# A change to a kernel

A Trainium2 kernel in raw Bass. Each change is traced through the code before it is run; then its result is given, and at the end why.

## The inputs

From the reference program:

~~~python
D_MODEL = 1024
BATCH = 1
SEQ = 256
DEPTH = 1
SC_WIDTH = D_MODEL // 4
SC_GROUPS = 4
SC_KERNEL = 3
SB_HEAD_DIM = 64
SB_HEADS = (D_MODEL // 4) // SB_HEAD_DIM
SB_WIDTH = SB_HEADS * SB_HEAD_DIM
SB_BLOCK = 128
SSM_INNER = D_MODEL // 2
SSM_HEAD_DIM = 64
SSM_HEADS = SSM_INNER // SSM_HEAD_DIM
SSM_GROUPS = 2
SSM_STATE = 64
SSM_CONV = 4
SSM_CHUNK = 256
SSM_CONV_DIM = SSM_INNER + 2 * SSM_GROUPS * SSM_STATE
N_BRANCH = 3
FFN_HIDDEN = -(-8 * D_MODEL // (3 * 256)) * 256
NORM_EPS = 1e-6
N_MOD = 6
PROJ_SIZES = (SC_WIDTH, SC_WIDTH, SC_WIDTH,
              SB_WIDTH, SB_WIDTH, SB_WIDTH,
              SSM_INNER, SSM_CONV_DIM, SSM_HEADS,
              D_MODEL, D_MODEL, D_MODEL)
IN_PROJ = sum(PROJ_SIZES)
MIX_WIDTH = D_MODEL
ATTN_WIDTH = MIX_WIDTH // 2
POOL_WIDTH = MIX_WIDTH - ATTN_WIDTH
N_HEADS = 8
HEAD_DIM = ATTN_WIDTH // N_HEADS
DILATED_BRANCHES = ((128, 1), (512, 4), (2048, 16))
MAX_SPAN = 2048
Q_BLOCK = 128
POOL_WINDOWS = (2, 4, 8, 16)
def setup_inputs(seed=0):
    out = dict(first_inputs(seed))
    for name, value in second_inputs(seed + 1).items():
        if name != "x":
            out[name + "_2"] = value
    return out
def setup_inputs(seed=0):
    import zlib
    import numpy as np
    out = dict(_drawn_inputs(seed))
    spreads = {}
    factors = {'ssm_conv_b': 8.0,
     'ssm_d': 6.394,
     'ssm_norm_w': 4.662,
     'b_ada_2': 5.412,
     'norm1_g_2': 5.341,
     'pool_scale_2': 3.599,
     'norm2_g_2': 3.697}
    for name, (base, spread) in spreads.items():
        noise = np.random.default_rng([zlib.crc32(name.encode()), seed]).standard_normal(out[name].shape)
        drawn = base * np.exp(spread * noise) if base else spread * noise
        out[name] = __import__('jax').numpy.asarray(drawn.astype(out[name].dtype))
    for name, factor in factors.items():
        out[name] = (out[name] * factor).astype(out[name].dtype)
    return out
~~~

## The kernel

This version passes the check below. Parts that the changes do not touch are left out, as marked.

~~~python
from collections import deque
from contextlib import ExitStack
import numpy as np
import concourse.bass as bass
from concourse import mybir
ALU = mybir.AluOpType
ACT = mybir.ActivationFunctionType
F32 = mybir.dt.float32
F32R = mybir.dt.float32r
U32 = mybir.dt.uint32
X = mybir.AxisListType.X
P = 128
D = 1024
T = 256
NT = T // P
KC = D // P
UNIT = 2048
RING = 3
FB = 22
PAIRS = FB // 2
HEADS = 8
TOPK = 16
# ... lines 23 to 25 left out
EXPERTS_EACH = HEADS * NT * TOPK
# ... lines 27 to 29 left out
EPS = 1e-6
# ... lines 31 to 40 left out
AT = {name: n for n, name in enumerate(ORDER)}
# ... lines 42 to 44 left out
HALF = 3 * UNIT // 4
# ... lines 46 to 52 stand in the diff
_used = deque()
# ... lines 54 to 63 left out
SMALL = {}
# ... lines 65 to 75 left out
def build(nc, stream, mod_w, small, x, band, final_g, experts, out):
    with ExitStack() as ctx:
# ... lines 78 to 81 left out
        def sem(name):
            return ctx.enter_context(nc.semaphore(name))
# ... lines 84 to 86 left out
        def cut(t, at, *dims):
            n = int(np.prod(dims))
            v = t[:, at:at + n]
            if len(dims) == 2:
                return v.rearrange("p (a b) -> p a b", a=dims[0])
            if len(dims) == 3:
                return v.rearrange("p (a b c) -> p a b c", a=dims[0], b=dims[1])
            return v
# ... lines 95 to 98 left out
        areaA = sb("areaA", 8216)
        areaB = sb("areaB", 9728)
        sm = sb("small", SMALL_N)
        x_sb = sb("x_sb", NT * D)[:, :].rearrange("p (t d) -> p t d", t=NT)
        xn = sb("xn", NT * D)[:, :].rearrange("p (t d) -> p t d", t=NT)
        hT_flat = sb("hT", KC * T)
        hT = hT_flat[:, :].rearrange("p (k t) -> p k t", k=KC)
        mT_flat = sb("mT", KC * T)
        mT = mT_flat[:, :].rearrange("p (k t) -> p k t", k=KC)
        diag = sb("diag", D)
        gate_row = sb("gate_row", D)
        spare = sb("spare", UNIT)
        scale_row = [areaB[:, 8192:8704], areaB[:, 8704:9216]]
        shift_row = [areaB[:, 9216:9728], areaA[:, 0:512]]
        modT = sb("modT", 96)
        cols = sb("cols", 64)
        stat = sb("stat", 64)
        dtb = sb("dtb", 192)
# ... lines 117 to 122 stand in the diff
        slot = [cut(ring, s * UNIT, UNIT) for s in range(RING)]
# ... lines 124 to 126 left out
        query_w += [spare[:, :], cut(mod_ring, 0, UNIT), cut(mod_ring, UNIT, UNIT), sm[:, held_at:held_at + UNIT],
                    cut(areaA, 6144, UNIT)]
# ... lines 129 to 168 left out
        hT_h, hT_l = rounded("hT_h", "mT", 0, KC, T), rounded("hT_l", "hT", 0, KC, T)
# ... lines 170 to 203 left out
        unit_done = sem("unit_done")
# ... lines 205 to 210 stand in the diff
        diag_ready, row_mm, row_ready = sem("diag_ready"), sem("row_mm"), sem("row_ready")
# ... lines 212 to 223 left out
        res_done = sem("res_done")
# ... lines 225 to 227 left out
        hTh_act, hT_lo = sem("hTh_act"), sem("hT_lo")
# ... lines 229 to 244 left out
        mod_summed, mod_used, mod_read = sem("mod_summed"), sem("mod_used"), sem("mod_read")
# ... lines 246 to 254 left out
            def wait(self, back=0):
                self.eng.wait_ge(self.s, self.n - back)
# ... lines 257 to 315 left out
        def _(pe):
            mm = nc.tensor.matmul
            def arrived(kind, j):
                u = AT[kind, j]
                if kind == "wq" and j >= 3:
                    pe.wait_ge(query_in[j], 16)
                    return query_w[j]
                pe.wait_ge(w_in[u % RING], 16 * (u // RING + 1))
                return slot[u % RING]
# ... lines 325 to 335 left out
            def mod_units(*ms):
                for m in ms:
                    pe.wait_ge(mod_summed, m + 1)
                    if m in MOD_READS:
                        pe.wait_ge(mod_read, MOD_EARLY // 2 + MOD_READS.index(m))
                    elif m in (4, 6):
                        pe.wait_ge(mod_read, (1, 3)[m // 2 - 2])
                    mod_sum_over_partitions(m)
            def gemm_T(w, bank, rhs, new=None):
                for b in range(2):
                    for k in range(KC):
                        if new is not None and b == 0:
                            hT_chunk(new, k)
                        at = (b * KC + k) * P
# ... lines 350 to 360 left out
                return mm(o, lhs[0], rhs[0], start=False, stop=stop, **kw)
            hT_parts = (hT_h, hT_l)
            def gemm3_T(w, bank, new=None):
                for b in range(2):
                    for k in range(KC):
                        if new is not None and b == 0:
                            hT_chunk(new, k)
                        at = (b * KC + k) * P
                        last = mm3(ps[:, bank, b * T:(b + 1) * T], [v[:, at:at + P] for v in w],
# ... lines 370 to 378 left out
            def proj_T(kind, j):
                w = arrived(kind, j)
                gemm_T(w, bank_free(), hT).then_inc(unit_done, 1)
            def transposes(n):
                for t in range(NT):
                    pe.wait_ge(xn_ready, NT * n + t + 1)
                    for k in range(KC):
                        last = nc.tensor.transpose(ps[:, B3 + k // 2, (k % 2) * T + t * P:(k % 2) * T + (t + 1) * P],
                                                   xn[:, t, k * P:(k + 1) * P], c_("ident"))
                        if t == NT - 1 and k % 2:
                            last.then_inc(x_T, 1)
            def hT_chunk(n, k):
                m = 2 * (k // 4) + k % 2 + 1
                if n == 0:
                    pe.wait_ge(hT_act, k + 1)
                elif k // 2 % 2:
                    pe.wait_ge(hT_dve, 4 * (n - 1) + m)
                elif n in (1, 2):
                    pe.wait_ge(hT_lo, 4 * (n - 1) + m)
                else:
                    pe.wait_ge(hT_act, 4 * n + 4 + m)
            def broadcast_half(n, h):
                pe.wait_ge(diag_ready, n + 1)
                if 2 * n + h > 0:
                    pe.wait_ge(row_ready, 2 * n + h)
                mm(ps[:, BX, :], c_("ones"), diag[:, 512 * h:512 * h + 512], start=True, stop=True)\
                    .then_inc(row_mm, 1)
            def broadcast_row(n):
                for h in range(2):
                    broadcast_half(n, h)
            def wide(kind, j, lhs, late_first=False):
                w = arrived(kind, j)
                bank = B3 + 2 * (j // 2)
                for t in range(NT):
                    for k in range(4):
                        kk = 4 * (j % 2) + k
# ... lines 415 to 552 left out
            for j in range(4):
# ... lines 554 to 560 left out
                at = 0
                for n, (y, kc) in enumerate(((ya, 2), (yb, 2), (yc, 4))):
                    for b in range(2):
                        for k in range(kc):
                            last = mm(ps[:, banks[n], b * T:(b + 1) * T], w[:, at:at + P], y[:, k, :],
                                      start=(k == 0), stop=(k == kc - 1))
# ... lines 567 to 589 stand in the diff
            pe.wait_ge(hid_ready, 1)
            gate_up(2, 0)
# ... lines 592 to 597 stand in the diff
                    pe.wait_ge(lo_dve, 3 * i + (u0 - SPLIT0 + 1 - 6))
# ... lines 599 to 602 left out
                gemm3_T(w, 0).then_inc(unit_done, 1)
# ... lines 604 to 606 left out
                w = parts_of(1)
# ... lines 608 to 619 stand in the diff
                if j >= 2:
                    pe.wait_ge(evac, 23 + j - 1)
                gemm3_T(w, j % 2, 2 if j == 0 else None).then_inc(unit_done, 1)
            def token_major(kind, bank):
                for j in range(2):
                    w = parts(kind, j)
                    for t in range(NT):
                        for k in range(4):
                            kk = 4 * j + k
                            last = mm3(ps[:, bank + t, :], [v[:, kk, t * P:(t + 1) * P] for v in hT_parts],
                                       [v[:, 512 * k:512 * k + 512] for v in w], kk == 0, kk == KC - 1)
                    last.then_inc(unit_done, 1)
            token_major("v2", B3)
            def att_scores(b):
# ... lines 634 to 636 left out
                for n in range(4):
# ... lines 638 to 640 left out
                    mm(ps[:, B3 + n, 0:P], q[:, 0:P], k[:, 0:P], start=True, stop=True)
                    last = mm(ps[:, B3 + n, P:384], q[:, P:T], k[:, :], start=True, stop=True)
                last.then_inc(at_s, 1)
            flat = ps[:, :, :].rearrange("p b n -> p (b n)")
            def att_transposes(b):
# ... lines 646 to 652 stand in the diff
                    for m in range(3):
                        at = 384 * n + P * m
                        last = nc.tensor.transpose(flat[:, at:at + P], pnrm[:, n, P * m:P * m + P], c_("ident"))
                last.then_inc(at_T, 1)
            def att_values(b):
# ... lines 658 to 660 left out
                else:
                    pe.wait_ge(row_ready, 6)
                for n in range(4):
                    h = 4 * b + n
                    r = slice(64 * (h % 2), 64 * (h % 2) + 64)
                    o = ps[r, BX, (n // 2) * T:(n // 2) * T + T]
                    mm(o, v2[:, 0, 64 * h:64 * h + 64], pT[:, n, 0:T], start=True, stop=True)
                    last = mm(o[:, P:T], v2[:, 1, 64 * h:64 * h + 64], pT[:, n, T:384], start=False, stop=True,
# ... lines 669 to 675 stand in the diff
            att_scores(1)
# ... lines 677 to 790 left out
        def _(act):
            step = Steps(act, act_step)
            A = nc.scalar.activation
# ... lines 794 to 817 stand in the diff
                    act.wait_ge(x_T, KC // 2 * (3 + t) + 2 * (k // 4) + 2)
                    A(hT[:, k, t * P:(t + 1) * P], ps[:, B3 + t + 2 * (k // 4), (k % 4) * P:(k % 4 + 1) * P],
                      ACT.Identity, scale=cols[:, 48 + k:49 + k], bias=cols[:, 56 + k:57 + k]).then_inc(hT_act, 1)
            def copy_out(kind, j, dst, func=ACT.Identity, scale=1.0, bank=0, w=512):
                act.wait_ge(unit_done, DONE(kind, j))
                src = ps[:, bank, :].rearrange("p (b t) -> p b t", b=2)
                A(dst, src, func, scale=scale).then_inc(evac, 1)
            def split_hi(u, i=0):
                act.wait_ge(w_in[u % RING], i * 16 + 16 * (u // RING + 1))
                if u >= SPLIT0 + RING:
                    act.wait_ge(unit_done, i * RING + (u - RING + 1))
                A(w_hi[u % RING], slot[u % RING], ACT.Identity).then_inc(hi_ready, 1)
# ... lines 830 to 832 left out
            def row_copy(n, halves):
                for h in range(2):
                    half_copy(n, h, halves[h])
# ... lines 836 to 873 left out
            for j in range(12):
# ... lines 875 to 882 left out
                if j == 6:
                    act.wait_ge(sb_out, 1)
                    A(yb, ps[:, BX, :].rearrange("p (b t) -> p b t", b=2), ACT.Identity).then_inc(sb_y, 1)
# ... lines 886 to 890 left out
                if j == 9:
                    act.wait_ge(yms, 1)
                    A(ysq[:, 0:2, :], ysq[:, 0:2, :], ACT.Sqrt).then_inc(yroot, 1)
# ... lines 894 to 906 stand in the diff
                act.wait_ge(unit_done, DONE("gu", f))
                A(sg[:, f, :], ps[:, f, 0:T], ACT.Silu).then_inc(silu_done, 1)
                split_hi(SPLIT0 + 3 + f)
            with act.Fori(1, PAIRS) as i:
                for f in range(2):
                    act.wait_ge(unit_done, 3 * i + (AT["gu", 2 + f] - 3 + 1))
                    act.wait_ge(hid_ready, 2 * i + (f - 1))
                    A(sg[:, f, :], ps[:, f, 0:T], ACT.Silu).then_inc(silu_done, 1)
                    if f == 0:
                        split_hi(SPLIT0 + 5 - 3, i)
# ... lines 917 to 929 stand in the diff
                copy_out("qk2", j, qk2[:, 2 * j:2 * j + 2, :], bank=j % 2)
                split_hi(AT["qk2", 3] + j)
            split_hi(AT["u2", 1])
            def token_major(kind, dst, bank):
                act.wait_ge(unit_done, DONE(kind, 1))
                for t in range(NT):
                    A(dst[:, t, :], ps[:, bank + t, :], ACT.Identity).then_inc(evac, 1)
            token_major("v2", v2, B3)
            def att_exp(b):
                act.wait_ge(at_max, b + 1)
                for n in range(4):
                    for t, (lo, hi) in enumerate(((0, P), (P, 384))):
                        A(pnrm[:, n, lo:hi], pexp[:, n, lo:hi], ACT.Exp, scale=0.125,
                          bias=stat[:, 4 * t + n:4 * t + n + 1]).then_inc(at_exp, 1)
            def pT_copy(b):
# ... lines 945 to 947 left out
                A(pT, flat_ps[:, 0:1536].rearrange("p (a b) -> p a b", a=4), ACT.Identity).then_inc(at_pT, 1)
            def o_copy(b):
                act.wait_ge(at_pv, b + 1)
# ... lines 951 to 956 stand in the diff
# ... lines 957 to 960 left out
            A(pooled, flat_ps[:, 0:1024].rearrange("p (a b) -> p a b", a=4), ACT.Identity).then_inc(pool_ev, 1)
            act.wait_ge(pool_out, 1)
            for g in range(4):
                A(mT[:, 4 + g, :], flat_ps[:, g * T:(g + 1) * T], ACT.Identity,
                  scale=c_("pool_scale", g, g + 1)).then_inc(act_step if g < 3 else pool_y, 1)
            step.n += 3
            pT_copy(1)
            row_copy(3, scale_row)
# ... lines 969 to 977 stand in the diff
            act.wait_ge(q_first_mm, 1)
            A(cut(qh[:, 0, :], 0, 2, T)[:, :, 0:P], cut(ps[:, 0, :], 0, 2, T)[:, :, 0:P], ACT.Identity)\
                .then_inc(q_first, 1)
            act.wait_ge(s_first_mm, 1)
            A(score[0][:, 0:T], ps[:, BM, 0:T], ACT.Identity).then_inc(s_first, 1)
# ... lines 983 to 985 left out
            act.wait_ge(unit_done, DONE("wq", 0))
            A(cut(qh[:, 0, :], 0, 2, T)[:, :, P:T], cut(ps[:, 0, :], 0, 2, T)[:, :, P:T], ACT.Identity).then_inc(evac, 1)
# ... lines 988 to 1018 left out
            for n in range(EXPERTS_EACH):
                weigh(n)
                for h in range(1, HEADS):
                    first = ROWS_BEFORE_QUERY[h]
                    if n == first + 2:
                        head_copy(h)
                        if h == 3:
                            half_copy(5, 0, gate_halves[0])
                    if h == 3 and n == first + 5:
                        half_copy(5, 1, gate_halves[1])
# ... lines 1029 to 1037 stand in the diff
                if n % (NT * TOPK) == (22 if n < NT * TOPK else 16) and n < EXPERTS_EACH - NT * TOPK:
# ... lines 1039 to 1048 stand in the diff
            act.wait_ge(last_out, 1)
            act.dma_start(out[P:2 * P, 512:], xn[:, 1, 512:]).then_inc(out_done, 16)
        @block.gpsimd
        def _(pool):
# ... lines 1053 to 1066 left out
            def split_lo(u, i=0):
                s = u % RING
                pool.wait_ge(hi_ready, i * RING + (u - SPLIT0 + 1))
                nc.gpsimd.tensor_tensor(w_lo[s][:, HALF:], slot[s][:, HALF:], w_hi[s][:, HALF:].bitcast(F32),
                                        ALU.subtract).then_inc(lo_pool, 1)
            def hT_split(n):
                for m, k in enumerate((0, 1, 4, 5)):
                    pool.wait_ge(hTh_act, 4 * (n - 1) + m + 1)
# ... lines 1075 to 1082 stand in the diff
            with pool.Fori(1, PAIRS - 1) as i:
# ... lines 1084 to 1088 left out
            pool.dma_start(cut(areaA, 4096, 2048), band).then_inc(band_in, 16)
# ... lines 1090 to 1095 left out
            for n in range(EXPERTS_EACH):
# ... lines 1097 to 1103 left out
                if n == EARLY_ROWS - 2:
                    pool.wait_ge(unit_done, DONE("wq", 0))
                if n in ROW_JOINS:
                    pool.wait_ge(unit_done, DONE("wq", ROW_JOINS[n][1]))
# ... lines 1108 to 1112 left out
        @block.vector
# ... lines 1114 to 1148 stand in the diff
            def mod_products(places, first, vec, wait_for):
                o = [mod_sum[:, n * T:(n + 1) * T] for n in (first, first + 1)]
                for k in range(KC):
                    for n in range(2):
                        w = places[n].rearrange("p (k c) -> p k c", k=KC)[:, k, :]
                        if k == 0:
                            ins = V.tensor_scalar(o[n], w, vec[:, k:k + 1], None, ALU.mult)
                        else:
                            wait_for(1 if k < KC - 1 or n == 0 else 0)
                            ins = V.scalar_tensor_tensor(out=o[n], in0=w, scalar=vec[:, k:k + 1], in1=o[n],
# ... lines 1159 to 1168 left out
            def mod_units(m0, m1, between=None):
                for m in range(m0, m1, 2):
                    if m == 0:
                        dve.wait_ge(c_silu, 1)
                    elif m >= 4:
                        dve.wait_ge(mod_used, m - 2 if m < MOD_EARLY else max(MOD_EARLY, m - 6))
                    for n in range(2):
                        dve.wait_ge(*mod_arrived(m + n))
                    vec = cols[:, 48 + 8 * (m // 24):56 + 8 * (m // 24)]
                    for at, ins in enumerate(mod_products([mod_place(m), mod_place(m + 1)], sum_place(m), vec,
                                                          step.wait)):
                        step(ins)
                        if at == 7 and between:
                            between()
            def early_columns(j):
# ... lines 1184 to 1192 left out
                V.tensor_copy(cols[:, 8 + 2 * j:10 + 2 * j], modT[:, 2 * j:2 * j + 2]).then_inc(col_ready, 1)
            def modulation(m0, m1):
                dve.wait_ge(mod_used, m1)
                V.tensor_tensor(modT[:, 2 * m0:2 * m1], ps[:, BM, 2 * m0:2 * m1], c_("mod_b", 2 * m0, 2 * m1),
                                ALU.add).then_inc(mod_read, 1)
                dve.wait_ge(mod_read, MOD_EARLY // 2 + MOD_READS.index(m1))
            ident8 = c_("ident").unsqueeze(1).to_broadcast([P, 8, P])
            diag3 = diag[:, :].rearrange("p (k n) -> p k n", k=8)
            def spread(n, vec):
                if n:
# ... lines 1203 to 1225 stand in the diff
            for k in range(4):
                for b in range(6):
# ... lines 1228 to 1232 left out
                    else:
                        step.wait(5)
                        ins = V.scalar_tensor_tensor(out=xbc[:, b, :], in0=xbc_raw[:, b, k:k + T], scalar=w,
# ... lines 1236 to 1355 left out
            for j in range(4):
                dve.wait_ge(unit_done, DONE("br", j))
# ... lines 1358 to 1364 left out
                step.wait()
                step(V.tensor_tensor(pr[0], pr[0], pr[1], ALU.add))
                step.wait()
# ... lines 1368 to 1378 stand in the diff
                V.tensor_tensor(hid[:, f, :], sg[:, f, :], up, ALU.mult).then_inc(hid_step, 1)
# ... lines 1380 to 1382 left out
                    .then_inc(hid_ready, 1)
# ... lines 1384 to 1389 stand in the diff
                split_lo(SPLIT0 + 5 - 3, i)
                dve.wait_ge(unit_done, 3 * i + (AT["dn", 0] - 3 + 1))
# ... lines 1392 to 1396 left out
                for ins in mod_products([mod_place(26), mod_place(27)], sum_place(MOD_FRONT), cols[:, 56:64],
                                        lambda n: dve.wait_ge(mod_step, 14 * i + (own[0] - n - 14))):
                    ins.then_inc(mod_step, 1)
                    own[0] += 1
# ... lines 1401 to 1416 stand in the diff
                split_lo(u)
            V.scalar_tensor_tensor(out=modT[:, 80:88], in0=modT[:, 80:88], scalar=1.0, in1=c_("norm2"),
                                   op0=ALU.add, op1=ALU.mult).then_inc(col_ready, 2)
            dve.wait_ge(col_ready, 13)
            V.tensor_copy(cols[:, 48:56], modT[:, 80:88]).then_inc(col_ready, 1)
            V.tensor_copy(cols[:, 56:64], modT[:, 72:80]).then_inc(col_ready, 1)
            for b in range(2):
# ... lines 1424 to 1426 left out
                for n in range(4):
                    slope = 2.0 ** (-(4 * b + n + 1))
                    ins = V.scalar_tensor_tensor(out=pexp[:, n, :], in0=c_("dist"), scalar=-8.0 * slope,
# ... lines 1430 to 1461 left out
            dve.wait_ge(row_ready, 6)
            for t in range(NT):
                if t == 0:
                    dve.wait_ge(wo2_first, 1)
                else:
                    dve.wait_ge(unit_done, DONE("wo2", 2))
                for n in range(2):
                    step(V.tensor_tensor(xn[:, t, 512 * n:512 * n + 512], ps[:, B3 + 2 * n + t, :],
# ... lines 1470 to 1479 stand in the diff
                V.tensor_scalar(xn[:, t, :], x_sb[:, t, :], r, None, ALU.mult).then_inc(xn_ready, 1)
            n_step = [0]
            def own(ins):
                ins.then_inc(route_step, 1)
# ... lines 1484 to 1641 left out
            for n in range(8, EXPERTS_EACH):
# ... lines 1643 to 1648 left out
                if n == EXPERTS_EACH - 12:
                    dve.wait_ge(row_ready, 12)
                    dve.wait_ge(row_used, EXPERTS_EACH - TOPK)
# ... lines 1652 to 1663 stand in the diff
                                           op0=ALU.mult, op1=ALU.mult).then_inc(out_ready, 1)
                if n == TOPK - 1:
                    scale_shift(1)
                if h < HEADS - 1:
                    at = (9, 12, 17, 21) if h == 0 else (3, 7, 11, 15)
                    if k in at[0::2]:
                        route_keys(h + 1, at.index(k) // 2)
                    if k in at[1::2]:
                        route_pairs(h + 1, at.index(k) // 2)
                    if k == at[3]:
                        less_maximum(h + 2)
# ... lines 1675 to 1687 stand in the diff
                                   in1=final_row[:, 0:512], op0=ALU.mult, op1=ALU.mult).then_inc(out_ready, 1)
# ... lines 1689 to 1733 left out
    at = np.cumsum([0, 768, 256, 256, 256, 512, 768, 8, 3072])
# ... lines 1735 to 1752 left out
    pieces = {
        "c": _cols(f["c"]), "c2": _cols(f["c_2"]),
        "mod_b": np.concatenate([_cols(f["mod_b"]), _cols(f["b_ada_2"])], 1),
        "g_pre_mix": _cols(f["g_pre_mix"]), "g_pre_ffn": _cols(f["g_pre_ffn"]),
        "g_post_mix": _cols(f["g_post_mix"]), "g_post_ffn": _cols(f["g_post_ffn"]),
        "norm1": _cols(f["norm1_g_2"]), "norm2": _cols(f["norm2_g_2"]), "ssm_b": _cols(f["ssm_conv_b"]),
# ... lines 1759 to 1785 left out
~~~

## The check

Each version is built for the chip and then run in the instruction-level simulator with its race detector on. The run must end, and the outputs must be finite and agree with the reference within bounds. A version can fail by a data race, a semaphore race, a deadlock, NaN or inf, wrong values, a read of memory that it has not written, or a refusal by the build. The simulator fills memory that was never written with NaN and refuses most reads of bytes that still belong to an earlier tile.

## Change 1, to the kernel above

~~~diff
--- before.py
+++ after.py
@@ -46,7 +46,7 @@
 MODS = 48
 MOD_EARLY = 8
 MOD_FRONT = 28
-MOD_READS = [8, 20, 48]
+MOD_READS = [8, 20, 24, 48]
 def DONE(kind, j):
     return AT[kind, j] + 1
 ROW_OF, USE_OF, ROW_BEFORE = [], [], []
@@ -117,6 +117,12 @@
         ps = ctx.enter_context(nc.psum_tensor("ps", [P, 8, 512], F32))
         BM, BX = 2, 7
         B3 = 3
+        def transposed(n, k):
+            if n == 0:
+                return by_tile(ps[:, B3 + k // 2, (k % 2) * T:(k % 2) * T + T])
+            return ps[:, B3 + 2 * (k // 4):B3 + 2 * (k // 4) + 2, (k % 4) * P:(k % 4 + 1) * P]
+        def by_tile(v):
+            return v.rearrange("p (t c) -> p t c", t=NT)
         def c_(name, a=0, b=None):
             lo, hi = SMALL[name]
             return sm[:, lo + a:(hi if b is None else lo + b)]
@@ -205,6 +211,8 @@
         dve_step, act_step = sem("dve_step"), sem("act_step")
         c_silu = sem("c_silu")
         sq_sum, mean_sq, root = sem("sq_sum"), sem("mean_sq"), sem("root")
+        y_tile, y_sq, y_mean, y_root = sem("y_tile"), sem("y_sq"), sem("y_mean"), sem("y_root")
+        gated, x_half, x_sq, x_mean, x_root = sem("gated"), sem("x_half"), sem("x_sq"), sem("x_mean"), sem("x_root")
         xn_ready, x_T, col_ready, hT_act, hT_dve = (sem("xn_ready"), sem("x_T"), sem("col_ready"), sem("hT_act"),
                                                     sem("hT_dve"))
         evac = sem("evac")
@@ -567,23 +575,44 @@
                             at += P
                 last.then_inc(unit_done, 1)
             pe.wait_ge(merged, 4)
-            for j in range(4):
+            for j in range(2):
                 wide("wo", j, mT)
-                if j < 2:
-                    broadcast_half(0, j)
-            mod_units(*range(20, MOD_FRONT))
-            transposes(1)
+                broadcast_half(0, j)
+            wo_rest = [arrived("wo", j) for j in (2, 3)]
+            for t in range(NT):
+                for j in range(2):
+                    for k in range(4):
+                        kk = 4 * j + k
+                        last = mm(ps[:, B3 + 2 + t, :], mT[:, kk, t * P:(t + 1) * P],
+                                  wo_rest[j][:, 512 * k:512 * k + 512], start=(kk == 0), stop=(kk == KC - 1))
+                    if t == 1:
+                        last.then_inc(unit_done, 1)
+                if t == 0:
+                    last.then_inc(y_tile, 1)
+            mod_units(*range(20, 24))
+            def transposes_by_tile(n):
+                for t in range(NT):
+                    pe.wait_ge(xn_ready, NT * n + t + 1)
+                    for k in range(KC):
+                        last = nc.tensor.transpose(ps[:, B3 + t + 2 * (k // 4), (k % 4) * P:(k % 4 + 1) * P],
+                                                   xn[:, t, k * P:(k + 1) * P], c_("ident"))
+                        if t == 1 and k % 4 == 3:
+                            last.then_inc(x_T, 2)
+            transposes_by_tile(1)
             def gate_up(j, bank):
                 gemm3_T(parts("gu", j), bank, 1 if j == 0 else None).then_inc(unit_done, 1)
             def down(w, first, final):
-                for f in range(2):
-                    for t in range(NT):
+                for a in range(2):
+                    for b in range(2):
+                        f, t = (b, a) if final else (a, b)
                         for n in range(2):
                             cols_f = slice(f * D + 512 * n, f * D + 512 * n + 512)
                             last = mm3(ps[:, B3 + 2 * n + t, :],
                                        [v[:, f, t * P:(t + 1) * P] for v in (hid_h, hid_l)],
                                        [v[:, cols_f] for v in w], first and f == 0, final and f == 1,
                                        skip_group_check=True)
+                    if final and a == 0:
+                        last.then_inc(y_tile, 1)
                 last.then_inc(unit_done, 1)
             gate_up(0, 0)
             gate_up(1, 1)
@@ -592,6 +621,7 @@
             pe.wait_ge(hid_ready, 2)
             down(parts("dn", 0), True, False)
             gate_up(3, 1)
+            mod_units(*range(24, MOD_FRONT))
             with pe.Fori(2, PAIRS) as i:
                 def parts_of(n):
                     u0 = AT["gu", 4] + n
@@ -608,12 +638,12 @@
                 pe.wait_ge(hid_ready, 2 * i)
                 down(w, False, False)
                 gemm3_T(parts_of(2), 1).then_inc(unit_done, 1)
+            broadcast_half(1, 0)
             mod_units(46, 47)
+            broadcast_half(1, 1)
             pe.wait_ge(hid_ready, FB)
             down(parts("dn", PAIRS - 1), False, True)
-            pe.wait_ge(res_done, 2)
-            broadcast_row(1)
-            transposes(2)
+            transposes_by_tile(2)
             evacs[0] = 24
             for j in range(4):
                 w = parts("qk2", j)
@@ -646,7 +676,7 @@
                 pe.wait_ge(at_p, b + 1)
                 if b == 0:
                     pe.wait_ge(evac, 31)
-                    pe.wait_ge(mod_read, MOD_EARLY // 2 + 2)
+                    pe.wait_ge(mod_read, MOD_EARLY // 2 + 3)
                 else:
                     pe.wait_ge(pool_y, 1)
                 for n in range(4):
@@ -669,7 +699,6 @@
                               skip_group_check=True)
                 last.then_inc(at_pv, 1)
             att_scores(0)
-            pe.wait_ge(res_done, 4)
             broadcast_row(2)
             token_major("u2", 0)
             att_transposes(0)
@@ -794,24 +823,37 @@
             def squares(n, source, outs):
                 for m, (s, o) in enumerate(zip(source, outs)):
                     A(o, s, ACT.Square, accum_out=stat[:, 8 * (n % 4) + m:8 * (n % 4) + m + 1]).then_inc(sq_sum, 1)
-            def residual_squares(n, m):
-                for t in range(NT):
-                    act.wait_ge(res_done, NT * (n - 1) + t + 1)
-                    A(xn[:, t, :], x_sb[:, t, :], ACT.Square, accum_out=stat[:, 8 * (m % 4) + t:8 * (m % 4) + t + 1])\
-                        .then_inc(sq_sum, 1)
+            def y_square(n, t, b):
+                at = 16 * n - 8 + 2 * t + b
+                A(spare[:, 1024 * t + 512 * b:1024 * t + 512 * b + 512], ps[:, B3 + 2 * b + t, :], ACT.Square,
+                  accum_out=stat[:, at:at + 1]).then_inc(y_sq, 1)
+            def y_square_root(n, t):
+                act.wait_ge(y_mean, NT * (n - 1) + t + 1)
+                A(stat[:, 30 + 4 * n + t:31 + 4 * n + t], stat[:, 46 + 4 * n + t:47 + 4 * n + t], ACT.Sqrt)\
+                    .then_inc(y_root, 1)
+            def x_squares(n, t):
+                for b in range(2):
+                    act.wait_ge(x_half, 4 * (n - 1) + 2 * t + b + 1)
+                    at = 16 * n - 4 + 2 * t + b
+                    A(cut(areaA, 6144 + 1024 * t + 512 * b, 512), x_sb[:, t, 512 * b:512 * b + 512], ACT.Square,
+                      accum_out=stat[:, at:at + 1]).then_inc(x_sq, 1)
+            def x_square_root(n, t):
+                act.wait_ge(x_mean, NT * (n - 1) + t + 1)
+                A(stat[:, 32 + 4 * n + t:33 + 4 * n + t], stat[:, 48 + 4 * n + t:49 + 4 * n + t], ACT.Sqrt)\
+                    .then_inc(x_root, 1)
             def square_root(n, w):
                 act.wait_ge(mean_sq, n + 1)
                 A(stat[:, 32 + 2 * (n % 8):32 + 2 * (n % 8) + w], stat[:, 48 + 2 * (n % 8):48 + 2 * (n % 8) + w],
                   ACT.Sqrt).then_inc(root, 1)
             def hT_part(n):
                 for k in range(KC) if n == 0 else (0, 1, 4, 5):
-                    act.wait_ge(x_T, KC // 2 * n + k // 2 + 1)
-                    src = ps[:, B3 + k // 2, (k % 2) * T:(k % 2) * T + T]
+                    act.wait_ge(x_T, KC // 2 * n + (k // 2 + 1 if n == 0 else 2 * (k // 4) + 2))
+                    src = transposed(n, k)
                     act.wait_ge(col_ready, 2 * (k // 2) + 2 if n == 0 else (8, 10, 11, 15)[n])
                     scale, bias = (cols[:, c + k:c + k + 1] for c in (16 * n, 16 * n + 8))
-                    A(hT[:, k, :], src, ACT.Identity, scale=scale, bias=bias).then_inc(hT_act, 1)
+                    A(by_tile(hT[:, k, :]), src, ACT.Identity, scale=scale, bias=bias).then_inc(hT_act, 1)
                     if n in (1, 2):
-                        A(hT_h[:, k, :], src, ACT.Identity, scale=scale, bias=bias).then_inc(hTh_act, 1)
+                        A(by_tile(hT_h[:, k, :]), src, ACT.Identity, scale=scale, bias=bias).then_inc(hTh_act, 1)
             def hT_tile(t):
                 act.wait_ge(col_ready, 15)
                 for k in range(KC):
@@ -894,13 +936,21 @@
             row_copy(0, gate_halves)
             act.wait_ge(merged, 4)
             split_hi(SPLIT0)
+            A(stat[:, 46:47], c_("ones", 0, 1), ACT.Sqrt)
+            act.wait_ge(unit_done, DONE("wo", 1))
+            y_square(1, 0, 0)
+            y_square(1, 1, 0)
+            act.wait_ge(y_tile, 1)
+            y_square(1, 0, 1)
+            y_square_root(1, 0)
+            x_squares(1, 0)
+            act.wait_ge(unit_done, DONE("wo", 3))
+            y_square(1, 1, 1)
+            x_square_root(1, 0)
+            y_square_root(1, 1)
+            x_squares(1, 1)
+            x_square_root(1, 1)
             split_hi(SPLIT0 + 1)
-            act.wait_ge(unit_done, DONE("wo", 3))
-            squares(1, [ps[:, B3 + b, :] for b in range(4)],
-                    [xn[:, b % 2, 512 * (b // 2):512 * (b // 2) + 512] for b in range(4)])
-            square_root(1, 2)
-            residual_squares(1, 2)
-            square_root(2, 2)
             hT_part(1)
             split_hi(SPLIT0 + 2)
             for f in range(2):
@@ -917,13 +967,21 @@
                         split_hi(SPLIT0 + 6 - 3, i)
                     else:
                         split_hi(SPLIT0 + 7 - 3, i)
+            act.wait_ge(gated, 4)
+            row_copy(1, gate_halves)
+            A(stat[:, 46:47], c_("ones", 0, 1), ACT.Sqrt)
+            act.wait_ge(y_tile, 2)
+            for b in range(2):
+                y_square(2, 0, b)
+            y_square_root(2, 0)
+            x_squares(2, 0)
             act.wait_ge(unit_done, DONE("dn", PAIRS - 1))
-            squares(3, [ps[:, B3 + b, :] for b in range(4)],
-                    [xn[:, b % 2, 512 * (b // 2):512 * (b // 2) + 512] for b in range(4)])
-            row_copy(1, gate_halves)
-            square_root(3, 2)
-            residual_squares(2, 4)
-            square_root(4, 2)
+            for b in range(2):
+                y_square(2, 1, b)
+            x_square_root(2, 0)
+            y_square_root(2, 1)
+            x_squares(2, 1)
+            x_square_root(2, 1)
             split_hi(AT["qk2", 2])
             hT_part(2)
             for j in range(4):
@@ -951,6 +1009,7 @@
                 A(mT[:, 2 * b:2 * b + 2, :], ps[:, BX, :].rearrange("p (b t) -> p b t", b=2), ACT.Identity)\
                     .then_inc(at_o, 1)
             flat_ps = ps[:, :, :].rearrange("p b n -> p (b n)")
+            act.wait_ge(gated, 8)
             row_copy(2, gate_halves)
             att_exp(0)
             token_major("u2", u2, 0)
@@ -969,9 +1028,9 @@
             o_copy(1)
             A(stat[:, 46:47], c_("ones", 0, 1), ACT.Sqrt)
             for t in range(NT):
-                act.wait_ge(res_done, 5 + t)
+                act.wait_ge(res_done, 1 + t)
                 A(xn[:, t, :], x_sb[:, t, :], ACT.Square, accum_out=stat[:, 8 + t:9 + t]).then_inc(sq_sum, 1)
-                act.wait_ge(mean_sq, 6 + t)
+                act.wait_ge(mean_sq, 2 + t)
                 A(stat[:, 42 + t:43 + t], stat[:, 58 + t:59 + t], ACT.Sqrt).then_inc(root, 1)
                 if t == 0:
                     hT_tile(0)
@@ -1029,9 +1088,9 @@
                     if n == (88 if h == 7 else first + (7 if h == 3 else 5)):
                         score_copy(h)
                 if n == EXPERTS_EACH - 11:
-                    act.wait_ge(res_done, NT * 3 + 1)
+                    act.wait_ge(res_done, NT + 1)
                     A(xn[:, 0, :], x_sb[:, 0, :], ACT.Square, accum_out=stat[:, 16:17]).then_inc(sq_sum, 1)
-                    act.wait_ge(mean_sq, 8)
+                    act.wait_ge(mean_sq, 4)
                     A(stat[:, 44:45], stat[:, 60:61], ACT.Sqrt).then_inc(root, 1)
                 if n == 7:
                     gate_exp(1)
@@ -1039,10 +1098,10 @@
                     gate_exp(n // (NT * TOPK) + 2)
             A(stat[:, 46:47], c_("ones", 0, 1), ACT.Sqrt)
             for b in range(2):
-                act.wait_ge(res_done, NT * 3 + 2 + b)
+                act.wait_ge(res_done, NT + 2 + b)
                 A(xn[:, 1, 512 * b:512 * b + 512], x_sb[:, 1, 512 * b:512 * b + 512], ACT.Square,
                   accum_out=stat[:, 18 + b:19 + b]).then_inc(sq_sum, 1)
-            act.wait_ge(mean_sq, 9)
+            act.wait_ge(mean_sq, 5)
             A(stat[:, 45:46], stat[:, 61:62], ACT.Sqrt).then_inc(root, 1)
             act.wait_ge(scale_out, 2)
             A(xn[:, 1, 512:], y_tmp[:, 0:512], ACT.Identity, scale=stat[:, 45:46]).then_inc(last_out, 1)
@@ -1075,8 +1134,8 @@
                     nc.gpsimd.tensor_tensor(hT_l[:, k, :], hT[:, k, :], hT_h[:, k, :].bitcast(F32),
                                             ALU.subtract).then_inc(hT_lo, 1)
             split_lo(SPLIT0)
+            hT_split(1)
             split_lo(SPLIT0 + 1)
-            hT_split(1)
             split_lo(SPLIT0 + 2)
             split_lo(SPLIT0 + 3)
             split_lo(SPLIT0 + 4)
@@ -1114,35 +1173,66 @@
         def _(dve):
             V = nc.vector
             step = Steps(dve, dve_step)
-            def rstd(n, pieces):
-                need = {0: 2, 1: 6, 2: 8, 3: 12, 4: 14, 5: 16, 6: 18}[n]
-                dve.wait_ge(sq_sum, need)
-                src = stat[:, 8 * (n % 4):8 * (n % 4) + 2]
-                if pieces == 2:
-                    step(V.tensor_tensor(stat[:, 8 * (n % 4) + 4:8 * (n % 4) + 6], src,
-                                         stat[:, 8 * (n % 4) + 2:8 * (n % 4) + 4], ALU.add))
-                    step.wait()
-                    src = stat[:, 8 * (n % 4) + 4:8 * (n % 4) + 6]
-                V.tensor_scalar(stat[:, 48 + 2 * (n % 8):50 + 2 * (n % 8)], src, 1.0 / D, EPS, ALU.mult, ALU.add)\
-                    .then_inc(mean_sq, 1)
-                dve.wait_ge(root, n + 1)
-                r = stat[:, 32 + 2 * (n % 8):34 + 2 * (n % 8)]
+            def normalise_input():
+                dve.wait_ge(sq_sum, 2)
+                V.tensor_scalar(stat[:, 48:50], stat[:, 0:2], 1.0 / D, EPS, ALU.mult, ALU.add).then_inc(mean_sq, 1)
+                dve.wait_ge(root, 1)
+                step(V.reciprocal(stat[:, 32:34], stat[:, 32:34]))
+                step.wait()
+                for t in range(NT):
+                    V.tensor_scalar(xn[:, t, :], x_sb[:, t, :], stat[:, 32 + t:33 + t], None, ALU.mult)\
+                        .then_inc(xn_ready, 1)
+            def mean_of_halves(at, out, ready):
+                step(V.tensor_tensor(stat[:, 16:17], stat[:, at:at + 1], stat[:, at + 1:at + 2], ALU.add))
+                step.wait()
+                V.tensor_scalar(stat[:, out:out + 1], stat[:, 16:17], 1.0 / D, EPS, ALU.mult, ALU.add)\
+                    .then_inc(ready, 1)
+            def y_statistics(n, t):
+                dve.wait_ge(y_sq, 4 * (n - 1) + (2 + 2 * t if n == 2 else 3 + t))
+                mean_of_halves(16 * n - 8 + 2 * t, 46 + 4 * n + t, y_mean)
+            def x_statistics(n, t):
+                dve.wait_ge(x_sq, 4 * (n - 1) + 2 * t + 2)
+                mean_of_halves(16 * n - 4 + 2 * t, 48 + 4 * n + t, x_mean)
+            def gate_y(t, b):
+                half = slice(512 * b, 512 * b + 512)
+                V.tensor_tensor(xn[:, t, half], ps[:, B3 + 2 * b + t, :], gate_row[:, half], ALU.mult).then_inc(gated, 1)
+            def add_y(n, t):
+                r = stat[:, 30 + 4 * n + t:31 + 4 * n + t]
+                dve.wait_ge(y_root, NT * (n - 1) + t + 1)
                 step(V.reciprocal(r, r))
                 step.wait()
-                return r
-            def normalise(n, r):
-                for t in range(NT):
-                    V.tensor_scalar(xn[:, t, :], x_sb[:, t, :], r[:, t:t + 1], None, ALU.mult).then_inc(xn_ready, 1)
+                dve.wait_ge(gated, 4 * (n - 1) + (2 + 2 * t if n == 2 else 3 + t))
+                for b in range(2):
+                    half = slice(512 * b, 512 * b + 512)
+                    V.scalar_tensor_tensor(out=x_sb[:, t, half], in0=xn[:, t, half], scalar=r, in1=x_sb[:, t, half],
+                                           op0=ALU.mult, op1=ALU.add).then_inc(x_half, 1)
+            def normalise_tile(n, t):
+                r = stat[:, 32 + 4 * n + t:33 + 4 * n + t]
+                dve.wait_ge(x_root, NT * (n - 1) + t + 1)
+                step(V.reciprocal(r, r))
+                step.wait()
+                V.tensor_scalar(xn[:, t, :], x_sb[:, t, :], r, None, ALU.mult).then_inc(xn_ready, 1)
+            def residual_and_norm(n, last_unit):
+                add_y(n, 0)
+                dve.wait_ge(unit_done, last_unit)
+                for b in (1,) if n == 1 else (0, 1):
+                    gate_y(1, b)
+                x_statistics(n, 0)
+                y_statistics(n, 1)
+                normalise_tile(n, 0)
+                add_y(n, 1)
+                x_statistics(n, 1)
+                normalise_tile(n, 1)
             def hT_part(n):
                 dve.wait_ge(col_ready, (8, 10, 11, 15)[n])
                 for k in (2, 3, 6, 7):
-                    dve.wait_ge(x_T, KC // 2 * n + k // 2 + 1)
-                    src = ps[:, B3 + k // 2, (k % 2) * T:(k % 2) * T + T]
+                    dve.wait_ge(x_T, KC // 2 * n + (k // 2 + 1 if n == 0 else 2 * (k // 4) + 2))
+                    src = transposed(n, k)
                     scale, bias = (cols[:, c + k:c + k + 1] for c in (16 * n, 16 * n + 8))
-                    ins = V.tensor_scalar(hT[:, k, :], src, scale, bias, ALU.mult, ALU.add)
+                    ins = V.tensor_scalar(by_tile(hT[:, k, :]), src, scale, bias, ALU.mult, ALU.add)
                     if n in (1, 2):
                         step(ins)
-                        step(V.tensor_scalar(hT_h[:, k, :], src, scale, bias, ALU.mult, ALU.add))
+                        step(V.tensor_scalar(by_tile(hT_h[:, k, :]), src, scale, bias, ALU.mult, ALU.add))
                         step.wait()
                         ins = V.tensor_tensor(hT_l[:, k, :], hT[:, k, :], hT_h[:, k, :].bitcast(F32), ALU.subtract)
                     ins.then_inc(hT_dve, 1)
@@ -1203,23 +1293,10 @@
                     dve.wait_ge(row_mm, 2 * n)
                 V.tensor_tensor(diag3, ident8, vec.unsqueeze(2).to_broadcast([P, 8, P]), ALU.mult)\
                     .then_inc(diag_ready, 1)
-            def residual(n, r, rows):
-                dve.wait_ge(row_ready, rows)
-                for t in range(NT):
-                    for b in (t, NT + t):
-                        lo = 512 * (b // 2)
-                        src = ps[:, B3 + b, :]
-                        if r is None:
-                            step(V.tensor_tensor(xn[:, t, lo:lo + 512], src, gate_row[:, lo:lo + 512], ALU.mult))
-                        else:
-                            step(V.scalar_tensor_tensor(out=xn[:, t, lo:lo + 512], in0=src, scalar=r[:, t:t + 1],
-                                                        in1=gate_row[:, lo:lo + 512], op0=ALU.mult, op1=ALU.mult))
-                    step.wait()
-                    V.tensor_tensor(x_sb[:, t, :], x_sb[:, t, :], xn[:, t, :], ALU.add).then_inc(res_done, 1)
             step(V.memset(xbc_raw[:, :, 0:3], 0.0))
             step(V.memset(cx[:, :, 0:2], 0.0))
             mod_units(0, 2)
-            normalise(0, rstd(0, 1))
+            normalise_input()
             for m in range(1, MOD_EARLY // 2):
                 mod_units(2 * m, 2 * m + 2, lambda: early_columns(m - 1))
             early_columns(MOD_EARLY // 2 - 1)
@@ -1368,11 +1445,16 @@
                 V.tensor_tensor(mT[:, 2 * j:2 * j + 2, :], pr[0], pr[2], ALU.add).then_inc(merged, 1)
             mod_units(26, MOD_FRONT)
             split_lo(SPLIT0)
+            dve.wait_ge(row_ready, 2)
+            dve.wait_ge(unit_done, DONE("wo", 1))
+            gate_y(0, 0)
+            gate_y(1, 0)
+            dve.wait_ge(y_tile, 1)
+            gate_y(0, 1)
+            y_statistics(1, 0)
+            residual_and_norm(1, DONE("wo", 3))
+            hT_part(1)
             split_lo(SPLIT0 + 1)
-            residual(0, rstd(1, 2), 2)
-            dve.wait_ge(res_done, 2)
-            normalise(1, rstd(2, 1))
-            hT_part(1)
             def hidden(f, i=0):
                 dve.wait_ge(silu_done, i * 2 + (f + 1))
                 up = ps[:, f, T:2 * T]
@@ -1384,6 +1466,10 @@
             split_lo(SPLIT0 + 2)
             hidden(0)
             hidden(1)
+            modulation(20, 24)
+            step(V.tensor_tensor(modT[:, 40:48], modT[:, 40:48], c_("g_post_ffn"), ALU.mult))
+            step.wait()
+            spread(1, modT[:, 40:48])
             split_lo(SPLIT0 + 3)
             split_lo(SPLIT0 + 4)
             with dve.Fori(1, PAIRS) as i:
@@ -1401,16 +1487,17 @@
                 hidden(1, i)
                 split_lo(SPLIT0 + 6 - 3, i)
                 split_lo(SPLIT0 + 7 - 3, i)
-            modulation(20, 48)
-            step(V.tensor_tensor(modT[:, 40:48], modT[:, 40:48], c_("g_post_ffn"), ALU.mult))
+            modulation(24, 48)
             step(V.scalar_tensor_tensor(out=cols[:, 32:40], in0=modT[:, 56:64], scalar=1.0, in1=c_("norm1"),
                                         op0=ALU.add, op1=ALU.mult))
             step.wait()
             V.tensor_copy(cols[:, 40:48], modT[:, 48:56]).then_inc(col_ready, 1)
-            spread(1, modT[:, 40:48])
-            residual(1, rstd(3, 2), 4)
-            dve.wait_ge(res_done, 4)
-            normalise(2, rstd(4, 1))
+            dve.wait_ge(row_ready, 4)
+            dve.wait_ge(y_tile, 2)
+            for b in range(2):
+                gate_y(0, b)
+            y_statistics(2, 0)
+            residual_and_norm(2, DONE("dn", PAIRS - 1))
             spread(2, modT[:, 64:72])
             hT_part(2)
             for u in range(AT["qk2", 2], SPLIT0 + SPLITS):
@@ -1470,10 +1557,10 @@
                                          gate_row[:, 512 * n:512 * n + 512], ALU.mult))
                 step.wait()
                 V.tensor_tensor(x_sb[:, t, :], x_sb[:, t, :], xn[:, t, :], ALU.add).then_inc(res_done, 1)
-                dve.wait_ge(sq_sum, 15 + t)
+                dve.wait_ge(sq_sum, 3 + t)
                 V.tensor_scalar(stat[:, 58 + t:59 + t], stat[:, 8 + t:9 + t], 1.0 / D, EPS, ALU.mult, ALU.add)\
                     .then_inc(mean_sq, 1)
-                dve.wait_ge(root, 6 + t)
+                dve.wait_ge(root, 2 + t)
                 r = stat[:, 42 + t:43 + t]
                 step(V.reciprocal(r, r))
                 step.wait()
@@ -1652,12 +1739,12 @@
                     last_residual(0, 0)
                     last_residual(0, 1)
                 if n == EXPERTS_EACH - 10:
-                    dve.wait_ge(sq_sum, 17)
+                    dve.wait_ge(sq_sum, 5)
                     V.tensor_scalar(stat[:, 60:61], stat[:, 16:17], 1.0 / D, EPS, ALU.mult, ALU.add)\
                         .then_inc(mean_sq, 1)
                 if n == EXPERTS_EACH - 8:
                     dve.wait_ge(final_in, 16)
-                    dve.wait_ge(root, 8)
+                    dve.wait_ge(root, 4)
                     step(V.reciprocal(stat[:, 44:45], stat[:, 44:45]))
                     step.wait()
                     V.scalar_tensor_tensor(out=xn[:, 0, :], in0=x_sb[:, 0, :], scalar=stat[:, 44:45], in1=final_row,
@@ -1675,13 +1762,13 @@
             for b in range(2):
                 dve.wait_ge(y_done, b + 1)
                 last_residual(1, b)
-            dve.wait_ge(res_done, NT * 3 + 3)
+            dve.wait_ge(res_done, NT + 3)
             V.tensor_tensor(y_tmp[:, 0:512], x_sb[:, 1, 512:], final_row[:, 512:], ALU.mult).then_inc(scale_out, 1)
-            dve.wait_ge(sq_sum, 19)
+            dve.wait_ge(sq_sum, 7)
             step(V.tensor_tensor(stat[:, 17:18], stat[:, 18:19], stat[:, 19:20], ALU.add))
             step.wait()
             V.tensor_scalar(stat[:, 61:62], stat[:, 17:18], 1.0 / D, EPS, ALU.mult, ALU.add).then_inc(mean_sq, 1)
-            dve.wait_ge(root, 9)
+            dve.wait_ge(root, 5)
             V.reciprocal(stat[:, 45:46], stat[:, 45:46]).then_inc(scale_out, 1)
             dve.wait_ge(scale_out, 2)
             V.scalar_tensor_tensor(out=xn[:, 1, 0:512], in0=x_sb[:, 1, 0:512], scalar=stat[:, 45:46],
~~~

### Trace

1. The diff, hunk by hunk.
- `MOD_READS` gains 24, so `mod_read` counts one more read of bank `BM` (2).
- `transposed`, `by_tile`: for n ≥ 1, chunk k of tile t sits in bank `B3 + t + 2*(k//4)`, columns `(k%4)*P`.
- Nine new semaphores: `y_tile`, `y_sq`, `y_mean`, `y_root`, `gated`, `x_half`, `x_sq`, `x_mean`, `x_root`.
- PE: `wo` 2 and 3 run tile by tile into banks 5, 6. `transposes_by_tile` is new. The final `down` is tile-major. Mod units 24..27 move before the loop. Broadcast 1 moves before the last `down`. Two `res_done` waits go.
- PE attention: the `mod_read` threshold goes from 6 to 7.
- ACT: `y_square` writes `spare`, `x_squares` writes `areaA` 6144..8192, with new `stat` columns. `gated` waits precede `row_copy(1)` and `row_copy(2)`. Later `res_done` and `mean_sq` thresholds drop by 4.
- Pool: `hT_split(1)` moves ahead of `split_lo(SPLIT0 + 1)`.
- DVE: per-tile residual and norm, `modulation(20, 24)` and `spread(1)` before the loop, `modulation(24, 48)` after it, and renumbered `sq_sum` and `root`.

2. Old counters. `sq_sum` loses 4+2+4+2 = 12: 15+t → 3+t, 17 → 5, 19 → 7. `root`, `mean_sq` and `res_done` each lose 4: 6+t → 2+t, 8 → 4, 9 → 5, 5+t → 1+t, `NT*3+1` = 7 → 3. All match. `x_T` still gains 4 per transposition (2 at k=3, 2 at k=7 of t=1).

3. New counters, n=1. ACT orders `y_square` as (0,0), (1,0), (0,1), (1,1). Tile 0 is complete at 3 and tile 1 at 4, which is `3 + t`. `gated` follows the same order. For n=2 the order is (0,0), (0,1), (1,0), (1,1): 4+2+2t gives 6 and 8. `x_half` reaches `4*(n-1)+2t+b+1` as written. Each semaphore has one incrementing engine.

4. Deadlock in n=1? DVE `y_statistics(1,0)` needs `y_sq` 3, given after `y_tile` 1. ACT `y_square_root(1,0)` needs that `y_mean`. `add_y(1,0)` feeds `x_squares(1,0)`. DVE `x_statistics(1,0)` then finds `x_sq` 2, and `y_statistics(1,1)` finds `y_sq` 4, because ACT issues `y_square(1,1,1)` before `x_square_root(1,0)`. The chain advances without a cycle, and n=2 has the same shape.

5. Modulation. PE `mod_units(20..23)` waits `mod_read` ≥ 4+1 = 5, as before. `mod_units(24..27)` waits 4+2 = 6, given by `modulation(20, 24)`, which needs `mod_used` ≥ 24 from units 20..23 and `hidden(1)` before it. PE is past `gate_up(1, 1)` by then. `modulation(24, 48)` gives 7, the new attention threshold. `modT[:, 40:48]` is exactly units 20..23, so `spread(1)` has its input.

6. Broadcast 1. `broadcast_half(1, 0)` waits `diag_ready` 2 and `row_ready` 2. `broadcast_half(1, 1)` waits `row_ready` 3, given by ACT after its loop and `gated` 4. `row_copy(1)` overwrites the gate row only after the four n=1 reads; `row_copy(2)` only after `gated` 8. `gate_halves` and `half_copy` are left out.

7. `stat` columns. y sums: 8..11 and 24..27. x sums: 12..15 and 28..31. Means: 50..53 and 54..57. Roots: 34..37 and 38..41. Is scratch 16 safe? Each reuse follows a `y_sq` or `x_sq` wait, or a `step.wait()` on a later DVE instruction. `x_statistics(n,0)` then `y_statistics(n,1)` writes 16 straight after the `tensor_scalar` that read it, with only the `y_sq` wait between; that is a same-engine write after read, possible to flag and not settled by the printed lines.

8. Transposes over live banks? t=0 writes banks 3 and 5 after `xn_ready` 3, which follows `gate_y(0, ·)` on DVE and `y_sq` 4. t=1 writes banks 4 and 6 after `xn_ready` 4, behind `gate_y(1, 1)` and `y_sq` 4. These overwrites are ordered.

9. PE against readers during `wo_rest`. After `DONE("wo", 1)` the readers touch banks 3 and 4 while PE writes 5, 6 and 7. After `y_tile` 1 they touch bank 5 while PE writes 6. In the final `down`, a=0 is t=0 (banks 3, 5), then t=1 writes banks 4, 6. PE and the readers stay on separate banks.

10. ACT against DVE in PSUM. Do both read one bank unordered? ACT runs `act.wait_ge(unit_done, DONE("wo", 1))` then `y_square(1, 0, 0)`, reading `ps[:, B3 + 0, :]`, bank 3, all 128 partitions. DVE runs `dve.wait_ge(unit_done, DONE("wo", 1))` then `gate_y(0, 0)`, reading `ps[:, B3 + 2*b + t, :]`, also bank 3. `gate_y(0, 0)` waits only on `row_ready` 2 and `unit_done`; `row_ready` 2 comes from `row_copy(0)`, earlier on ACT than the squares. `y_square` waits on no DVE semaphore later than `merged` 4. The first DVE wait on `y_sq` comes in `y_statistics(1, 0)`, after three `gate_y` calls.

The removed code had that order: `residual(0, rstd(1, 2), 2)` waited `sq_sum` 6 and `root` 2 before DVE read banks 3..6. That wait went with the removed block.

The same pairs recur: bank 4 (`y_square(1,1,0)`, `gate_y(1,0)`), bank 5 after `y_tile` 1, bank 6 after `DONE("wo", 3)`, and all four banks for n=2 after `y_tile` 2 and `DONE("dn", PAIRS - 1)`. The Trainium skill, "PSUM — Partial Sum Buffer", states that two engines on one bank and quadrant at once collide, a ScalarE read against a VectorE read included, and that the readers get wrong data. Both engines are released by one increment, so the accesses are unordered on every schedule.

11. `hT_part`, n=1. ACT takes k = 0, 1, 4, 5 and DVE k = 2, 3, 6, 7. Before, `B3 + k//2` gave ACT banks 3, 5 and DVE banks 4, 6. Now k = 0..3 all read banks 3 and 4, and both engines wait `x_T` ≥ 4+2 = 6; k = 4..7 all read banks 5 and 6 at `x_T` 8. The columns are disjoint, the banks and quadrants are shared, and the same page says disjoint columns still collide. This is a second unordered pairing, and it repeats for n=2.

12. Dump targets. `spare` and `areaA` 6144..8192 are `query_w` places. The DMAs that fill them and the other tenants of `areaA` are left out, so the order against the new Square outputs cannot be formed from the printed lines.

13. Operands. `gate_y` has one PSUM input and an SBUF output. `transposed(n, k)` for n ≥ 1 has shape [128, 2, 128] and matches `by_tile(hT[:, k, :])`; its bank step stays inside the partition row of `ps`. `wo_rest` holds two of three ring slots at once, and `DONE("wo", 2)` and `DONE("wo", 3)` arrive in order during t=1.

14. Weighing. The counts agree and no wait cycle appears. The first fault is step 10: ACT `y_square(1, 0, 0)` and DVE `gate_y(0, 0)` read bank 3 with nothing between them, unordered on every schedule. Step 11 follows as a second certain bank sharing. Steps 7 and 12 are only possible. The forecast is a data race in the form of a PSUM bank conflict; a pass would need the detector to let two unordered readers of a bank through.

Verdict before the run: it fails with a data race (chance of passing: 30 in 100).

### Result

The version failed with a data race.

~~~text
PsumBankConflict: PSUM bank conflict (core 0): DVE READ(ps) and the earlier Activation READ(ps) both use PSUM bank 3, partitions 0-31, and nothing orders them: the earlier instruction is Activation instruction #59 and engine DVE is only synchronized with Activation instructions through #57.
Prior Instruction I-3083 : ACT Activation wait:S[unit_done]>=29 out=[dt.float32@spare_set:[[2048, 128], [1, 512]], dt.float32@stat_set+8:[[64, 128], [1, 1]]] in=[dt.float32@ps_set+1536:[[4096, 128], [1, 512]], 0, 1, 0] func=ActivationFunctionType.Square  update:S[y_sq]++1
Current Instruction I-7306 : DVE TensorTensor wait:S[unit_done]>=29 out=[dt.float32@xn_set:[[2048, 128], [1, 512]]] in=[dt.float32@ps_set+1536:[[4096, 128], [1, 512]], dt.float32@gate_row_set:[[1024, 128], [1, 512]]] op=AluOpType.mult  update:S[gated]++1
~~~

## Trying a fix

Step 10 found this: Activation #59 is `y_square(1, 0, 0)`, and the DVE TensorTensor is `gate_y(0, 0)`; both read bank 3 after `unit_done` 29, with DVE synchronized only through #57. Each `gate_y` needs its square's `y_sq` count. Step 11's sharing in `hT_part` needs separate banks.

~~~diff
--- before.py
+++ after.py
@@ -121,5 +121,6 @@
             if n == 0:
                 return by_tile(ps[:, B3 + k // 2, (k % 2) * T:(k % 2) * T + T])
-            return ps[:, B3 + 2 * (k // 4):B3 + 2 * (k // 4) + 2, (k % 4) * P:(k % 4 + 1) * P]
+            bank, at = B3 + 2 * (k // 2 % 2), (2 * (k // 4) + k % 2) * P
+            return ps[:, bank:bank + 2, at:at + P]
         def by_tile(v):
             return v.rearrange("p (t c) -> p t c", t=NT)
@@ -594,8 +595,9 @@
                 for t in range(NT):
                     pe.wait_ge(xn_ready, NT * n + t + 1)
-                    for k in range(KC):
-                        last = nc.tensor.transpose(ps[:, B3 + t + 2 * (k // 4), (k % 4) * P:(k % 4 + 1) * P],
+                    for k in (0, 1, 4, 5, 2, 3, 6, 7):
+                        at = (2 * (k // 4) + k % 2) * P
+                        last = nc.tensor.transpose(ps[:, B3 + t + 2 * (k // 2 % 2), at:at + P],
                                                    xn[:, t, k * P:(k + 1) * P], c_("ident"))
-                        if t == 1 and k % 4 == 3:
+                        if t == 1 and k in (5, 7):
                             last.then_inc(x_T, 2)
             transposes_by_tile(1)
@@ -848,5 +850,5 @@
             def hT_part(n):
                 for k in range(KC) if n == 0 else (0, 1, 4, 5):
-                    act.wait_ge(x_T, KC // 2 * n + (k // 2 + 1 if n == 0 else 2 * (k // 4) + 2))
+                    act.wait_ge(x_T, KC // 2 * n + (k // 2 + 1 if n == 0 else 2))
                     src = transposed(n, k)
                     act.wait_ge(col_ready, 2 * (k // 2) + 2 if n == 0 else (8, 10, 11, 15)[n])
@@ -1194,5 +1196,8 @@
                 dve.wait_ge(x_sq, 4 * (n - 1) + 2 * t + 2)
                 mean_of_halves(16 * n - 4 + 2 * t, 48 + 4 * n + t, x_mean)
+            y_gate_count = [0]
             def gate_y(t, b):
+                y_gate_count[0] += 1
+                dve.wait_ge(y_sq, y_gate_count[0])
                 half = slice(512 * b, 512 * b + 512)
                 V.tensor_tensor(xn[:, t, half], ps[:, B3 + 2 * b + t, :], gate_row[:, half], ALU.mult).then_inc(gated, 1)
@@ -1227,5 +1232,5 @@
                 dve.wait_ge(col_ready, (8, 10, 11, 15)[n])
                 for k in (2, 3, 6, 7):
-                    dve.wait_ge(x_T, KC // 2 * n + (k // 2 + 1 if n == 0 else 2 * (k // 4) + 2))
+                    dve.wait_ge(x_T, KC // 2 * n + (k // 2 + 1 if n == 0 else 4))
                     src = transposed(n, k)
                     scale, bias = (cols[:, c + k:c + k + 1] for c in (16 * n, 16 * n + 8))
~~~

`gate_y` and `y_square` run in one order, so waits for `y_sq` 1 to 8 separate every pair without a cycle. ACT's chunks 0, 1, 4, 5 move to banks 3 and 4 and are transposed first; DVE's move to 5 and 6. `x_T` still gains 4, and tile 0 keeps banks 3 and 5. The remaining risk is the left-out tenants of `spare` and `areaA`, and scratch column 16. A pass is more likely than not. Chance of passing: 72 in 100.

The patched version failed with a data race.

~~~text
RaceCondition: Single-core race (core 0)
WRITE(stat) without proper synchronization with prior op READ(stat) which is DVE instruction #373, but this WRITE is only synchronized with DVE instructions through #372.
Prior Instruction I-7329 : DVE TensorScalarPtr wait:S[dve_step]>=264 out=[dt.float32@stat_set+52:[[64, 128], [1, 1]]] in=[dt.float32@stat_set+16:[[64, 128], [1, 1]], 0.0009765625, 0.000001] op0=AluOpType.mult reverse0=False op1=AluOpType.add reverse1=False apply_transpose=False is_tensor_scalar_addr=False is_scalar_tensor_tensor=False is_tensor_tensor_scan=False negate_second_output=False  update:S[x_mean]++1
Current Instruction I-7331 : DVE TensorTensor wait:S[y_sq]>=4 out=[dt.float32@stat_set+16:[[64, 128], [1, 1]]] in=[dt.float32@stat_set+10:[[64, 128], [1, 1]], dt.float32@stat_set+11:[[64, 128], [1, 1]]] op=AluOpType.add  update:S[dve_step]++1
~~~

### A second try, on top of the first

The first try cured the bank sharing at its printed place; a fault it hid now shows, flagged as possible in step 7. DVE #373 is the TensorScalarPtr of `x_statistics(1, 0)`: it reads `stat` column 16 and writes 52. The TensorTensor of `y_statistics(1, 1)` then overwrites 16, waiting only for `y_sq` 4, so it is synchronized with its own engine through #372, the addition before. The single scratch column in `mean_of_halves`, added by the change, set this off; for n=2 the slip recurs. A repair can wait for that read or give each sum its own column. Adding into column `at` does the latter with no new wait: ACT has finished writing it, each call has its own `at`, and ACT later waits for `y_mean` or `x_mean`.

~~~diff
--- before.py
+++ after.py
@@ -1186,7 +1186,7 @@
                         .then_inc(xn_ready, 1)
             def mean_of_halves(at, out, ready):
-                step(V.tensor_tensor(stat[:, 16:17], stat[:, at:at + 1], stat[:, at + 1:at + 2], ALU.add))
+                step(V.tensor_tensor(stat[:, at:at + 1], stat[:, at:at + 1], stat[:, at + 1:at + 2], ALU.add))
                 step.wait()
-                V.tensor_scalar(stat[:, out:out + 1], stat[:, 16:17], 1.0 / D, EPS, ALU.mult, ALU.add)\
+                V.tensor_scalar(stat[:, out:out + 1], stat[:, at:at + 1], 1.0 / D, EPS, ALU.mult, ALU.add)\
                     .then_inc(ready, 1)
             def y_statistics(n, t):
~~~

The eight sums now use columns 8, 10, 12, 14 and 24, 26, 28, 30, so no call overwrites what an earlier one reads; `step.wait()` still orders each sum before its mean. An in-place elementwise operation is already used for `reciprocal(r, r)`. No count changes. The run stopped in the first residual, so `hT_part`, n=2 and the left-out users of `spare` and `areaA` remain untested, which holds the chance down. Chance of passing: 71 in 100.

The patched version passed the check.

The pass confirms that nothing else in this simulated run was in conflict; the patched version was not run on a chip. Together the edits cure the faults with no more order than needed. The new bank layout in `hT_part` was never tested alone. Given up: the overlap of a square with the gating of its own bank, and DVE's start on chunks 2 and 3 before 6 and 7 are transposed.

## Why change 1 failed

The rule is in the Trainium skill, "PSUM — Partial Sum Buffer": two engines must not access one bank and quadrant at once, reads against reads included. Before the change, `rstd(1, 2)` waited for `sq_sum` 6 before `residual` read these banks. That page reports a collision error and wrong data for the readers, so on a chip the results would be at risk whenever the reads overlap (not run).

The second rule is the check's: for VectorE instructions like these two, program order on the engine does not order a write after an earlier read of the same bytes. The old `rstd` gave each call its own scratch columns.

The trace in hindsight. The forecast was right. Step 10 decided it. The second fault that showed was step 7's doubt on `stat` column 16, which the first try listed as a remaining risk and left in place: the check counts that write after read as a race. Step 7 was wrong to call it not settled by the printed lines, and step 14 to call it only possible: the `y_sq` 4 wait covers ACT's `y_square(1, 1, 1)`, which ACT issues after waiting for `x_half` 2, and nothing in that chain waits for DVE's later read of column 16. Step 11's bank sharing in `hT_part` was never reported, because the first try had already separated the banks; it rests on the printed lines alone. Steps 6 and 12 rested on left-out lines. The patched version leaves those accesses as they were and passed, which speaks for them in the checker only.

To carry over. When a change lets ScalarE and VectorE both start on a matmul result from the same semaphore, list the PSUM bank each reads and find the wait that orders one engine behind the other, since two reads of one bank and quadrant also collide. Redo that list whenever a PSUM layout changes under an existing split of chunks between the two engines. Look also for a scratch column that one engine reads and then overwrites with no wait that covers the read.
